# A change to a kernel

A Trainium2 kernel in raw Bass for eight cores. Each change is traced through the code before it is run; then its result is given, and at the end why.

## The inputs

From the reference program:

~~~python
D_MODEL = 1024
BATCH = 32
SEQ = 2048
DEPTH = 1
N_MEM = 256
DIL_PATTERNS = ((128, 1), (512, 4), (2048, 16))
N_DIL_GROUPS = len(DIL_PATTERNS)
DIL_HEADS = 8
DIL_HEAD_DIM = D_MODEL // 16
DIL_WIDTH = DIL_HEADS * DIL_HEAD_DIM
RET_HEADS = 4
RET_QK_DIM = D_MODEL // 16
RET_V_DIM = 2 * RET_QK_DIM
RET_QK_WIDTH = RET_HEADS * RET_QK_DIM
RET_V_WIDTH = RET_HEADS * RET_V_DIM
RET_CHUNK = 128
MEM_HEADS = 4
MEM_HEAD_DIM = D_MODEL // 8
MEM_WIDTH = MEM_HEADS * MEM_HEAD_DIM
N_BRANCHES = 3
D_FF = 2816
CONV_WIDTH = 3
NORM_EPS = 1e-6
MASK_VALUE = -1e30
DIL_COLS = N_DIL_GROUPS * 3 * DIL_WIDTH
RET_COLS = 2 * RET_QK_WIDTH + 2 * RET_V_WIDTH
IN_COLS = DIL_COLS + RET_COLS + MEM_WIDTH + N_BRANCHES * D_MODEL
kernel_name = "hybrid_dilated_retention_memory_block"
def setup_inputs(seed: int = 0) -> dict:
    key = jax.random.key(seed)
    ks = jax.random.split(key, 24)
    f32 = jnp.float32
    def normal(k, shape, scale):
        return jax.random.normal(k, shape, f32) * scale
    def gain(k, shape):
        return 1.0 + 0.02 * jax.random.normal(k, shape, f32)
    base_logit = jnp.log(jnp.exp2(5.0 + jnp.arange(RET_HEADS, dtype=f32)) - 1.0)
    ret_decay_logit = base_logit[None, None, :] + 0.1 * jax.random.normal(ks[6], (DEPTH, 2, RET_HEADS), f32)
    return {
        'x': normal(ks[0], (BATCH, SEQ, D_MODEL), 1.0),
        'mem': normal(ks[1], (BATCH, N_MEM, D_MODEL), 1.0),
        'norm1_g': gain(ks[2], (DEPTH, D_MODEL)),
        'w_in': normal(ks[3], (DEPTH, D_MODEL, IN_COLS), D_MODEL ** -0.5),
        'dil_q_norm_g': gain(ks[4], (DEPTH, N_DIL_GROUPS, DIL_HEAD_DIM)),
        'dil_k_norm_g': gain(ks[5], (DEPTH, N_DIL_GROUPS, DIL_HEAD_DIM)),
        'ret_decay_logit': ret_decay_logit,
        'ret_gn_g': gain(ks[7], (DEPTH, RET_V_WIDTH)),
        'mem_norm_g': gain(ks[8], (DEPTH, D_MODEL)),
        'w_mem_kv': normal(ks[9], (DEPTH, D_MODEL, 2 * MEM_WIDTH), D_MODEL ** -0.5),
        'mem_q_norm_g': gain(ks[10], (DEPTH, MEM_HEAD_DIM)),
        'mem_k_norm_g': gain(ks[11], (DEPTH, MEM_HEAD_DIM)),
        'w_branch_dil': normal(ks[12], (DEPTH, DIL_WIDTH, D_MODEL), DIL_WIDTH ** -0.5),
        'w_branch_ret': normal(ks[13], (DEPTH, RET_V_WIDTH, D_MODEL), RET_V_WIDTH ** -0.5),
        'w_branch_mem': normal(ks[14], (DEPTH, MEM_WIDTH, D_MODEL), MEM_WIDTH ** -0.5),
        'w_out': normal(ks[15], (DEPTH, D_MODEL, D_MODEL), D_MODEL ** -0.5),
        'norm2_g': gain(ks[16], (DEPTH, D_MODEL)),
        'w_ffn_in': normal(ks[17], (DEPTH, D_MODEL, 2 * D_FF), D_MODEL ** -0.5),
        'ffn_conv_w': normal(ks[18], (DEPTH, CONV_WIDTH, D_FF), CONV_WIDTH ** -0.5),
        'ffn_conv_b': normal(ks[19], (DEPTH, D_FF), 0.01),
        'w_ffn_out': normal(ks[20], (DEPTH, D_FF, D_MODEL), D_FF ** -0.5),
    }
~~~

## The kernel

This version passes the check below. Parts that the changes do not touch are left out, as marked.

~~~python
import numpy as np
from contextlib import ExitStack
import concourse.bass as bass
import concourse.mybir as mybir
from concourse.bass_utils import run_bass_kernel_spmd
F32 = mybir.dt.float32
BF16 = mybir.dt.bfloat16
AF = mybir.ActivationFunctionType
ALU = mybir.AluOpType
S = 2048
D = 1024
NCORES = 8
# ... lines 13 to 23 left out
P_DQG, P_DKG = 24, 27
# ... lines 25 to 30 left out
NP = 136
# ... lines 32 to 37 left out
class Prog:
    ENG = ("tensor", "vector", "scalar", "gpsimd", "sync")
    def __init__(self, nc, ctx):
        self.nc = nc
        self.ctx = ctx
        self.ops = []
        self.res = {}
        self.out_dmas = []
    def _r(self, key):
        if key not in self.res:
# ... lines 48 to 81 left out
    def ready(self, reads, writes):
        t = 0.0
        for d in self.deps(reads, writes):
            if self.ops[d]["t"] > t:
                t = self.ops[d]["t"]
        return t
    def emit(self):
# ... lines 89 to 97 left out
                    if o["eng"] == "tensor" or kind == 2:
# ... lines 99 to 105 left out
        for e in self.ENG:
            eng_sem[e] = self.ctx.enter_context(nc.semaphore("sem_" + e))
        dma_sem = {}
        dma_cnt = {}
        for i, o in enumerate(ops):
            if o["dma"] is not None:
                k = o["dma"]
                if k not in dma_sem:
                    dma_sem[k] = self.ctx.enter_context(nc.semaphore("dsem_%d" % len(dma_sem)))
# ... lines 115 to 118 left out
            elif needed[i]:
                eng_cnt[o["eng"]] += 1
                o["tok"] = (eng_sem[o["eng"]], eng_cnt[o["eng"]])
                o["inc"] = (eng_sem[o["eng"]], 1)
# ... lines 123 to 128 left out
        def run(e, name):
            waited = {}
            for i in by_eng[name]:
                o = ops[i]
                w = {}
                for d in o["deps"]:
                    sem, val = ops[d]["tok"]
                    key = id(sem)
                    if key not in w or w[key][1] < val:
                        w[key] = (sem, val)
                for key, (sem, val) in w.items():
                    if waited.get(key, 0) >= val:
                        continue
                    waited[key] = val
                    e.wait_ge(sem, val)
# ... lines 144 to 151 left out
        with nc.Block() as block:
            @block.tensor
            def _(e):
                run(e, "tensor")
            @block.vector
            def _(e):
                run(e, "vector")
            @block.scalar
            def _(e):
                run(e, "scalar")
            @block.gpsimd
            def _(e):
                run(e, "gpsimd")
            @block.sync
# ... lines 166 to 174 stand in the diff
        self.gen = gen
        self.lane = lane
        self.head = None
        self.ready = 0.0
class Lane:
    def __init__(self, name, items, width):
        self.name = name
        self.items = iter(items)
        self.width = width
        self.active = 0
class Op:
    def __init__(self, eng, fns, rd, wr, busy, lat=0.0, dma=None, is_out=False, tag=None):
        self.eng = eng
        self.fns = fns
        self.rd = rd
        self.wr = wr
        self.busy = busy
        self.lat = lat
        self.dma = dma
        self.is_out = is_out
        self.tag = tag
class Sched:
    RESERVE = 2
    def __init__(self, P):
        self.P = P
        self.free_t = {e: 0.0 for e in P.ENG}
        self.dma_t = 0.0
        self.tag = {}
        self.pools = {}
        self.pwait = {}
        self.done = set()
        self.cnts = {}
        self.twait = {}
        self.val = {}
        self.refs = {}
        self.heads = []
        self.queue = []
        self.alive = 0
    def lane(self, name, items, width):
        ln = Lane(name, items, width)
        self._fill(ln)
    def _fill(self, ln):
        while ln.active < ln.width:
            try:
                prio, gen = next(ln.items)
            except StopIteration:
                return
# ... lines 222 to 240 stand in the diff
                if pool != "ps":
                    break
            if hit is None:
                return
            ws.remove(hit)
            self.queue.append((hit[0], got[0] if hit[1] == 1 else got))
    def _advance(self, task, send):
        while True:
            try:
                it = task.gen.send(send)
            except StopIteration:
                self.alive -= 1
                if task.lane is not None:
                    task.lane.active -= 1
                    self._fill(task.lane)
                return
            send = None
            if isinstance(it, (Op, tuple)) and (isinstance(it, Op) or isinstance(it[0], Op)):
                task.head = it if isinstance(it, tuple) else (it,)
                task.ready = self.P.ready(task.head[0].rd, task.head[0].wr) + 0.06
                self.heads.append(task)
# ... lines 262 to 270 stand in the diff
                self.pools[it[1]].extend(it[2])
                self._grant(it[1])
            elif kind == "wait":
                if it[1] not in self.done:
                    self.twait.setdefault(it[1], []).append(task)
                    return
            elif kind == "set":
                self._set(it[1])
            elif kind == "cnt":
                c = self.cnts.get(it[1], 0) + 1
                self.cnts[it[1]] = c
                if c == it[2]:
                    self._set(it[1])
            elif kind == "spawn":
                self.alive += 1
                self.queue.append((Task(it[1], it[2], None), None))
            elif kind == "unref":
                self.refs[it[1]] -= 1
# ... lines 289 to 295 stand in the diff
    def _set(self, tok):
        self.done.add(tok)
        for t in self.twait.pop(tok, []):
            self.queue.append((t, None))
    def run(self):
        while True:
            while self.queue:
                t, s = self.queue.pop(0)
# ... lines 304 to 322 left out
            self.note(o.eng, s, s + o.busy, t, tuple(sorted(set(k for k, v in self.pwait.items() if v))))
            self.free_t[o.eng] = s + o.busy
            if o.dma is not None:
# ... lines 326 to 328 left out
                end = s + o.busy + o.lat
            self.P.commit(o.eng, o.fns, o.rd, o.wr, o.dma, o.is_out, end)
            t.head = None
# ... lines 332 to 339 stand in the diff
    return ("wait", tok)
def SET(*tok):
    return ("set", tok)
# ... lines 343 to 346 left out
def SPAWN(prio, gen):
    return ("spawn", prio, gen)
def _n(ap):
    n = 1
    for d in list(ap.shape)[1:]:
        n *= int(d)
    return n
def f_mm(out, lhsT, rhs, st, sp):
    return lambda e: e.matmul(out, lhsT=lhsT, rhs=rhs, start=st, stop=sp)
def f_tr(out, in_, ident):
    return lambda e: e.transpose(out=out, in_=in_, identity=ident)
def PE(fns, ns, rd, wr, tag="f"):
    return Op("tensor", fns, rd, wr, sum(max(n / 2400.0 + 0.0025, 0.055) for n in ns) * (0.55 if tag == "r" else 1.0), 0.17, tag=tag)
def ACT(out, in_, func, rd, wr, scale=1.0, bias=None, accum=None, tag=None):
    kw = {"out": out, "in_": in_, "func": func, "scale": scale}
    if bias is not None:
        kw["bias"] = bias
    if accum is not None:
        kw["accum_out"] = accum
    d = 0.17 + 0.00083 * _n(out) + (0.09 if bias is not None else 0.0)
    return Op("scalar", [lambda e: e.activation(**kw)], rd, wr, d - 0.07, 0.12, tag=tag)
def ACOPY(out, in_, rd, wr):
    return Op("scalar", [lambda e: e.copy(out=out, in_=in_)], rd, wr, 0.10 + 0.00083 * _n(out), 0.12)
# ... lines 370 to 375 stand in the diff
def TS(out, in0, s1, s2, op0, op1, rd, wr):
    def f(e):
        if op1 is None:
            return e.tensor_scalar(out=out, in0=in0, scalar1=s1, scalar2=s2, op0=op0)
        return e.tensor_scalar(out=out, in0=in0, scalar1=s1, scalar2=s2, op0=op0, op1=op1)
    return Op("vector", [f], rd, wr, 0.2 + _n(out) / 1920.0, 0.06)
def VCOPY(out, in_, rd, wr):
    return Op("vector", [lambda e: e.tensor_copy(out=out, in_=in_)], rd, wr, 0.157 + _n(out) / 960.0, 0.06)
# ... lines 384 to 389 left out
def DMA(eng, pairs, rd, wr, key, nbytes, is_out=False):
    def one(o, i):
        return lambda e: e.dma_start(out=o, in_=i)
    return Op(eng, [one(o, i) for o, i in pairs], rd, wr, (0.9 if eng == "gpsimd" else 0.08) * len(pairs),
              nbytes / 180e3, dma=key, is_out=is_out)
SEQ_US = 1300.0
def build(nseq=NSEQ):
# ... lines 397 to 413 left out
    with ExitStack() as ctx:
        P = Prog(nc, ctx)
        sc = Sched(P)
        def sb(name, shape, dt):
            return ctx.enter_context(nc.sbuf_tensor(name, list(shape), dt))
        par = sb("par", [128, NP], F32)
        cf = sb("cf", [128, 256], F32)
        cb = sb("cb", [128, 512], BF16)
        rc = sb("rc", [128, 1544], F32)
        lg = sb("lg", [128, 16], F32)
        st = sb("st", [128, 16], F32)
# ... lines 425 to 431 stand in the diff
        def avf(kb, n):
            o = int(kb * 512)
            return arena[:, o:o + 2 * n].bitcast(F32)
        def kk(kb, size):
# ... lines 436 to 453 stand in the diff
        ydil = av(68, 8192).rearrange("p (c t) -> p c t", c=4)
        def yk(base, c, tt):
            return [base + 4 * c + tt]
        rq, rk = av(52, 2048), av(56, 2048)
        rv = av(60, 4096).rearrange("p (n c) -> p n c", n=16)
        SA = [av(76, 2048).rearrange("p (n v) -> p n v", n=16), av(80, 2048).rearrange("p (n v) -> p n v", n=16)]
        SAk = [76, 80]
        dqs, dks = [av(84, 2048), av(88, 2048)], [av(92, 2048), av(96, 2048)]
        dvs = [av(100 + 6 * i, 3072).rearrange("p (n c) -> p n c", n=16) for i in range(2)]
# ... lines 463 to 468 stand in the diff
        merged = av(84, 16384).rearrange("p (c t) -> p c t", c=8)
        yT = av(36, 45056).rearrange("p (j t) -> p j t", j=NJ)
        ubuf = avf(142, 2050)
        cbuf = avf(151, 2048)
# ... lines 473 to 484 left out
        def pcol(i):
            return par[:, i:i + 1]
        def setup():
# ... lines 488 to 509 left out
            for ch in range(2):
                for dr in range(2):
                    yield ACT(xtab[dr][:, ch, :], t2.ap[:, 128 + 128 * dr:256 + 128 * dr], AF.Exp, t2.keys + ["lg"], ["rc"],
                              scale=lg[:, 8 + ch * 2 + dr:9 + ch * 2 + dr], tag="ln")
            yield ACT(gC, lg[:, 8:12], AF.Exp, ["lg"], ["rc"], scale=128.0, tag="ln")
            yield SET("setup")
        def setup_cb():
            yield DMA("gpsimd", [(cb[:], cst_d[:, 0:512])], [], ["cb"], "cb", 260e3)
        def setup_wv():
            wv32 = avf(68, 4096)
# ... lines 520 to 526 stand in the diff
            yield TS(mean, mean, 1.0 / 128, None, ALU.mult, None, [160], [160])
# ... lines 528 to 538 stand in the diff
                    yield WAIT("hT", 0, after)
                yield DMA(eng, pairs_fn(buf.ap), [] if after is None else hk(after), buf.keys if extra is None else buf.keys[0:1], buf.keys[0] if pl == "W" else "X%d" % buf.keys[0], nbytes)
                yield SET(*name)
                if extra is not None:
                    yield WAIT("wvc")
                    yield DMA("sync", extra[0](buf.ap), extra[1], [buf.keys[0] + "v"], buf.keys[0] + "v", extra[2])
                    yield SET(*name, "v")
            return gen()
# ... lines 547 to 550 left out
        def norm_tail(xb, xbk, tcol, gcol, dkeys, dst=None):
            dstT = hT if dst is None else dst
            bk = yield GET("ps", 1, True)
            pv = bk.ap[:].bitcast(BF16)
# ... lines 555 to 564 left out
        def proj(bk, w, wk, coff, rhs, rk_, n, m=128):
# ... lines 566 to 573 left out
        def add_seq(b):
            T0 = b * SEQ_US
            def a_task(t):
# ... lines 577 to 579 left out
                if b == 0:
                    xa = Buf(avf(84 + 4 * t, 1024), kk(84 + 4 * t, 4))
                else:
                    xa = yield GET("ax")
# ... lines 584 to 597 stand in the diff
            def start_rmd():
                if b > 0:
                    yield WAIT("F2done", b - 1)
# ... lines 601 to 604 left out
                    yield WAIT("wvc")
                for st_ in range(2):
                    yield MEMSET(dvs[st_][:, :, 64:128], 1.0, [], kk(100 + 6 * st_, 6))
# ... lines 608 to 614 stand in the diff
                yield WAIT("rmd", b)
                yield WAIT("hT", b, tt)
                yield WAIT("w", b, "rg")
                w = sc.val[("w", b, "rg")][1]
                bk = yield GET("ps")
                yield from proj(bk, wv8(w.ap, 512), w.keys, h * 128, hslice(tt), hk(tt), 512)
                yield ACT(yret[:, h, tt * 512:(tt + 1) * 512], bk.ap[:], AF.Silu, bk.keys, yk(36, h, tt), tag="silu")
# ... lines 622 to 658 left out
            def r_scan(ch, dr, g4):
# ... lines 660 to 666 left out
                ns = order[4 * g4:4 * g4 + 4]
                lo = min(ns)
                bk = yield GET("ps", 1, True)
                pv = bk.ap[:].bitcast(BF16)
# ... lines 671 to 679 left out
                fns = []
# ... lines 681 to 700 left out
                yield SET("scan", b, cb_, g4)
            def r_y(ch, tt):
                yield WAIT("scan", b, ch * 2, 3)
                yield WAIT("scan", b, ch * 2 + 1, 3)
                yield WAIT("gate", b)
                tsl = slice(tt * 512, (tt + 1) * 512)
# ... lines 707 to 713 stand in the diff
                bs = yield GET("ps", 2, True)
                fns = []
                for li in range(4):
                    for hh in range(2):
                        n = tt * 4 + li
                        hp = slice(hh * 64, (hh + 1) * 64)
                        fns.append(f_mm(bs[hh].ap[:, li * 128:(li + 1) * 128], rk[hp, n * 128:(n + 1) * 128], rq[hp, n * 128:(n + 1) * 128], True, True))
# ... lines 721 to 737 left out
                for hh in range(2):
                    h = 2 * ch + hh
                    ta = tas[hh]
                    yield PE([f_mm(by[hh].ap[:, li * 128:(li + 1) * 128], rv[:, tt * 4 + li, hh * 128:(hh + 1) * 128],
                                   ta.ap[:, li * 128:(li + 1) * 128], False, li == 3) for li in range(4)], [128] * 4,
                             ta.keys + kk(60 + 2 * tt, 2), by[hh].keys)
                    yield SQ(ta.ap, by[hh].ap[:], by[hh].keys, ta.keys)
                    bv = yield GET("ps", 1, True)
                    yield PE([f_mm(bv.ap[:], o128, ta.ap, True, True)], [512], ta.keys + ["cb"], bv.keys)
                    yield PUT("b16", ta)
                    rb = yield GET("r32")
                    yield from rstd(rb, bv.ap[:], bv.keys)
# ... lines 750 to 756 stand in the diff
                its = []
                for tt in range(4):
                    o = T0 + tb0 + (1.0 if ch == 0 else 8.0) * 7 * tt
                    its += [(o, r_qk(ch, 0, tt)), (o + 1, r_qk(ch, 1, tt)), (o + 2, r_v(ch, 2 * tt)), (o + 3, r_v(ch, 2 * tt + 1))]
# ... lines 761 to 767 stand in the diff
                mt32 = avf(112, 1024)
                mtk = kk(112, 4)
                for mt in range(2):
                    yield DMA("sync", [(mt32, mem_d[b, mt * 128:(mt + 1) * 128, :])], [], mtk, "memx", 524e3)
                    s_ = yield GET("st")
                    xb = yield GET("r32")
                    xbv = xb.ap.bitcast(BF16)
# ... lines 775 to 781 left out
                for h in range(4):
                    bk = yield GET("ps")
                    yield from proj(bk, wv8(wk_.ap, 512), wk_.keys, h * 128, [memnT[:, kc, :] for kc in range(8)], kk(88, 4), NMEM)
                    sq = yield GET("b16")
# ... lines 786 to 789 left out
                    rb = yield GET("r32")
# ... lines 791 to 808 left out
            def m_task(h, tt):
# ... lines 810 to 820 left out
                rb = yield GET("r32")
# ... lines 822 to 827 left out
                for mt in range(2):
                    bs = yield GET("ps", 1, True)
# ... lines 830 to 840 left out
                rb = yield GET("r32")
                yield ACT(rb.ap, bd.ap[:], AF.Ln, bd.keys, rb.keys, tag="ln")
                yield PUT("ps", bd)
                yield ACT(rb.ap, rb.ap, AF.Exp, rb.keys, rb.keys, scale=-1.0, tag="ln")
                yield TT(ymem[:, h, tt * 512:(tt + 1) * 512], bo.ap[:], rb.ap, ALU.mult, bo.keys + rb.keys, yk(52, h, tt))
                yield PUT("ps", bo)
                yield PUT("r32", rb)
# ... lines 848 to 854 stand in the diff
                st_ = u % 2
                yield WAIT("dmem", b)
                if u == 1:
# ... lines 858 to 864 left out
            def d_qk(u, which, tt):
                c, g = cgs[u]
                r = DIL[g][1]
                st_ = u % 2
                yield from d_pre(u)
                w = sc.val[("w", b, "d%d" % u)][1]
                dst = dqs[st_] if which == 0 else dks[st_]
                dk_ = kk((84 if which == 0 else 92) + 4 * st_, 4)
                dv_ = dst.rearrange("p (c i) -> p c i", c=r)
                gcol = (P_DQG if which == 0 else P_DKG) + g
# ... lines 875 to 893 stand in the diff
                r = DIL[g][1]
                nt = S // r // 128
                st_ = u % 2
                yield from d_pre(u)
                w = sc.val[("w", b, "d%d" % u)][1]
                wv = wv8(w.ap, 384)
                bk = yield GET("ps")
                for li in range(4):
                    ti = q4 * 4 + li
                    cl, m = divmod(ti, nt)
                    t0 = cl + r * 128 * m
                    tts = sorted(set((t0 + r * i) // 512 for i in (0, 127))) if r < 16 else [0, 1, 2, 3]
                    yield PE([f_mm(bk.ap[:, li * 128:(li + 1) * 128], hT[:, kc, t0:t0 + r * 127 + 1:r], wv[:, kc, 256:384], kc == 0, kc == 7)
                              for kc in range(8)], [140] * 8, w.keys + [("hT", x) for x in tts], bk.keys)
                yield UNREF("w", b, "d%d" % u)
                yield EVICT(dvs[st_][:, q4 * 4:(q4 + 1) * 4, :].rearrange("p n (b c) -> p n b c", b=3)[:, :, 0:3:2, :],
                            bk.ap[:].rearrange("p (n b c) -> p n b c", n=4, b=2), bk.keys, kk(100 + 6 * st_, 6))
                yield PUT("ps", bk)
                yield CNT(4, "v", b, u)
            its, its2 = [], []
            for u in range(12):
# ... lines 915 to 924 stand in the diff
                nt = S // r // 128
                if nt == 1:
                    return [(cl, None) for cl in range(0, r, 4)]
                return [(cl, m) for cl in range(r) for m in range(0, nt, 2)]
            def d_s(u, i):
                c, g = cgs[u]
                r = DIL[g][1]
                nsub = S // r
                nt = nsub // 128
                st_ = u % 2
                yield WAIT("qk", b, u)
                if u == 0:
                    yield WAIT("mpre", b)
# ... lines 938 to 945 stand in the diff
                    for k4 in range(4):
                        for hh in range(2):
                            hp = slice(hh * 64, (hh + 1) * 64)
                            cs = slice((cl + k4) * 128, (cl + k4 + 1) * 128)
                            fns.append(f_mm(bs[hh].ap[:, k4 * 128:(k4 + 1) * 128], dk[hp, cs], dq[hp, cs], True, True))
                            ns.append(128)
                else:
                    for ii in range(2):
                        m = m0 + ii
                        x0, x1 = (64 if m == 0 else 0), (192 if m == nt - 1 else 256)
                        if m == 0:
                            lo = 64
                        if m == nt - 1:
                            hi = 448
                        q0 = cl * nsub + 128 * m - 64
                        for hh in range(2):
                            hp = slice(hh * 64, (hh + 1) * 64)
                            fns.append(f_mm(bs[hh].ap[:, ii * 256 + x0:ii * 256 + x1], dk[hp, cl * nsub + 128 * m:cl * nsub + 128 * (m + 1)],
# ... lines 964 to 983 stand in the diff
                r = DIL[g][1]
                nsub = S // r
                nt = nsub // 128
                st_ = u % 2
                dv = dvs[st_]
                dvk = kk(100 + 6 * st_, 6)
                yield WAIT("v", b, u)
                units = d_units(u)
                vsl = (slice(0, 128), slice(64, 192))
                evs = []
                prev = None
                def ev_gen(bn, views, avs, pre):
                    for tok in pre:
                        yield WAIT(*tok)
                    for hh in range(2):
                        if g == 0:
                            yield VCOPY(avs[hh], views[hh], bn[hh].keys, acck[hh])
                        else:
                            yield TT(avs[hh], avs[hh], views[hh], ALU.add, bn[hh].keys + acck[hh], acck[hh])
                        yield PUT("ps", bn[hh])
                    yield CNT(4, "ev", b, u)
                pre = []
                if g > 0:
                    pre.append(("ev", b, u - 1))
                elif c > 0:
                    pre.append(("norm", b, c - 1))
                pr = DT + UP * (u + 1) - 20
                bn = None
# ... lines 1012 to 1056 stand in the diff
                    yield SPAWN(pr, d_norm(c, u))
            def d_norm(c, u):
                yield WAIT("ev", b, u)
                if c >= 2:
                    yield WAIT("ydone", b, 1)
                for q in range(4):
                    sl = slice(q * 512, (q + 1) * 512)
                    rb = yield GET("r32")
# ... lines 1065 to 1072 stand in the diff
            for u in range(12):
                nu = len(d_units(u))
                for i in range(nu):
                    its.append((DT + UP * (u + 1) - 30 + UP * i / nu, d_s(u, i)))
                its2.append((DT + UP * (u + 1) - 25, d_pv(u)))
            sc.lane("Ds", its, 3)
            sc.lane("Dv", its2, 1)
            GT = T0 + 545
            ybs = ((ydil, 68), (yret, 36), (ymem, 52))
            def g_task(oc, tt):
# ... lines 1083 to 1088 left out
                tsl = slice(tt * 512, (tt + 1) * 512)
                ms = None
                for bi in (1, 2, 0):
# ... lines 1092 to 1099 left out
                    yb, base = ybs[bi]
# ... lines 1101 to 1104 left out
                    if bi == 1:
                        ms = sg
# ... lines 1107 to 1116 left out
            def o_load(t):
# ... lines 1118 to 1120 left out
                kb = 116 + 4 * t if t < 6 else 36 + 4 * (t - 6)
# ... lines 1122 to 1126 left out
            def o_task(t):
# ... lines 1128 to 1142 left out
                xb = yield GET("xb")
# ... lines 1144 to 1209 left out
            its, its2, its3 = [], [], []
# ... lines 1211 to 1252 left out
            def wa(name, fn, nbytes, refs, t, **kw):
                wl.append((T0 + t, wload(("w", b, name), fn, nbytes, refs, **kw)))
# ... lines 1255 to 1264 left out
            def ldd(u):
# ... lines 1266 to 1270 left out
                wa("d%d" % u, f, 1.57e6, 12, 60 + 37 * u, after=2 if b == 0 and u == 0 else None)
            def ldg(oc):
                def f(ap):
                    v = wv8(ap, 384)
# ... lines 1275 to 1281 stand in the diff
            wa("mk", cols8(w_kv[:, 0:512], 512), 2.1e6, 1, 50, after=None if b else 3)
            wa("mv", cols8(w_kv[:, 512:1024], 512), 2.1e6, 1, 51)
            for u in range(12):
                if u:
# ... lines 1286 to 1317 left out
        build.last = (max(o["t"] for o in P.ops), dict(sc.free_t))
# ... lines 1319 to 1360 left out
    for ch in range(2):
        for dr in range(2):
# ... lines 1363 to 1389 left out
~~~

## The check

Each version is built for the chip and then run in the instruction-level simulator with its race detector on. The run must end, and the outputs must be finite and agree with the reference within bounds. A version can fail by a data race, a semaphore race, a deadlock, NaN or inf, wrong values, a read of memory that it has not written, or a refusal by the build. The simulator fills memory that was never written with NaN and refuses most reads of bytes that still belong to an earlier tile.

## Change 1, to the kernel above

~~~diff
--- before.py
+++ after.py
@@ -166,9 +166,11 @@
             def _(e):
                 run(e, "sync")
 class Buf:
-    def __init__(self, ap, keys):
+    def __init__(self, ap, keys, num=0, base=None):
         self.ap = ap
         self.keys = keys
+        self.num = num
+        self.base = self if base is None else base
 class Task:
     def __init__(self, prio, gen, lane):
         self.prio = prio
@@ -222,19 +224,39 @@
             ln.active += 1
             self.alive += 1
             self.queue.append((Task(prio, gen, ln), None))
-    def _try_get(self, pool, n, short):
+    def _try_get(self, pool, n, short, adj=False):
         fr = self.pools[pool]
         need = n if (pool != "ps" or short) else n + self.RESERVE
         if len(fr) < need:
             return None
-        return [fr.pop(0) for _ in range(n)]
+        if pool != "ps":
+            return [fr.pop(0) for _ in range(n)]
+        free = {x.num: x for x in fr}
+        got = []
+        if adj:
+            for x in fr:
+                if x.num % 2 == 0 and x.num + 1 in free:
+                    got = [x, free[x.num + 1]]
+                    break
+            if not got:
+                return None
+        else:
+            for _ in range(n):
+                now = self.free_t["tensor"]
+                x = min((y for y in fr if y not in got),
+                        key=lambda y: (max(self.P.ready([], y.keys) - now, 0.0), (y.num ^ 1) in free))
+                got.append(x)
+                del free[x.num]
+        for x in got:
+            fr.remove(x)
+        return got
     def _grant(self, pool):
         ws = self.pwait.get(pool)
         while ws:
             ws.sort(key=lambda x: x[0].prio)
             hit = None
             for w in ws:
-                got = self._try_get(pool, w[1], w[2])
+                got = self._try_get(pool, w[1], w[2], w[3])
                 if got is not None:
                     hit = w
                     break
@@ -262,9 +284,9 @@
                 return
             kind = it[0]
             if kind == "get":
-                pool, n, short = it[1], it[2], it[3]
+                pool = it[1]
                 ws = self.pwait.setdefault(pool, [])
-                ws.append((task, n, short))
+                ws.append((task,) + it[2:])
                 self._grant(pool)
                 return
             if kind == "put":
@@ -289,7 +311,7 @@
                 if self.refs[it[1]] == 0:
                     pool, buf = self.val[it[1]]
                     if pool is not None:
-                        self.pools[pool].append(buf)
+                        self.pools[pool].append(buf.base)
                         self._grant(pool)
     def note(self, *a):
         pass
@@ -332,8 +354,8 @@
             self._advance(t, None)
         if self.alive:
             raise RuntimeError("%d tasks never ended, waiting for %s and %s" % (self.alive, list(self.twait), [k for k, v in self.pwait.items() if v]))
-def GET(pool, n=1, short=False):
-    return ("get", pool, n, short)
+def GET(pool, n=1, short=False, adj=False):
+    return ("get", pool, n, short, adj)
 def PUT(pool, *bufs):
     return ("put", pool, list(bufs))
 def WAIT(*tok):
@@ -370,6 +392,9 @@
 def TT(out, in0, in1, op, rd, wr, fast=False):
     return Op("vector", [lambda e: e.tensor_tensor(out=out, in0=in0, in1=in1, op=op)], rd, wr,
               0.157 + _n(out) / (1920.0 if fast else 960.0), 0.06)
+def GTT(out, in0, in1, op, rd, wr, fast=False):
+    return (TT(out, in0, in1, op, rd, wr, fast),
+            Op("gpsimd", [lambda e: e.tensor_tensor(out=out, in0=in0, in1=in1, op=op)], rd, wr, 0.2 + _n(out) / 700.0, 0.1))
 def STT(out, in0, scalar, in1, op0, op1, rd, wr):
     return Op("vector", [lambda e: e.scalar_tensor_tensor(out=out, in0=in0, scalar=scalar, in1=in1, op0=op0, op1=op1)],
               rd, wr, 0.2 + _n(out) / 960.0, 0.06)
@@ -425,7 +450,8 @@
         hT = sb("hT", [128, 8, S], BF16)
         NKB = 167
         arena = sb("arena", [128, NKB * 512], BF16)
-        psb = [ctx.enter_context(nc.psum_tensor("ps%d" % i, [128, 512], F32)) for i in range(8)]
+        psp = [ctx.enter_context(nc.psum_tensor("ps%d" % i, [128, 1024], F32)) for i in range(4)]
+        psb = [psp[i // 2][:, 512 * (i % 2):512 * (i % 2) + 512] for i in range(8)]
         def av(kb, n):
             o = int(kb * 512)
             return arena[:, o:o + n]
@@ -436,18 +462,21 @@
             return list(range(int(kb), int(kb + size)))
         def pool(name, kb, size, n, view):
             sc.pools[name] = [Buf(view(kb + i * size), kk(kb + i * size, size)) for i in range(n)]
-        sc.pools["ps"] = [Buf(psb[i], ["ps%d" % i]) for i in range(8)]
-        sc.pools["W"] = [Buf(av(9 * i, 4608), ["w%d" % i, "w%dv" % i]) for i in range(4)]
+        sc.pools["ps"] = [Buf(psb[i], ["ps%d" % i], i) for i in range(8)]
+        sc.pools["W"] = [Buf(av(9 * i, 4608), ["w%d" % i, "w%dv" % i], i) for i in range(4)]
+        sc.pools["sq"] = [Buf(av(9 * i + 8, 512), [9 * i + 8]) for i in range(4)]
         pool("X", 124, 8, 2, lambda o: av(o, 4096))
-        pool("r32", 142, 2, 5, lambda o: avf(o, 512))
-        pool("b16", 152, 1, 10, lambda o: av(o, 512))
-        pool("P", 128, 1, 6, lambda o: av(o, 512))
+        pool("r32", 142, 2, 7, lambda o: avf(o, 512))
+        pool("b16", 156, 1, 6, lambda o: av(o, 512))
+        pool("P", 128, 2, 3, lambda o: av(o, 1024))
         pool("ax", 142, 4, 3, lambda o: avf(o, 1024))
         pool("x2", 154, 2, 4, lambda o: avf(o, 512))
         pool("xb", 162, 2, 2, lambda o: av(o, 1024))
+        sc.pools["xb0"] = [Buf(av(kb, 1024), kk(kb, 2)) for kb in (162, 164, 148, 150)]
         sc.pools["st"] = [Buf(st[:, i:i + 1], ["st%d" % i]) for i in range(4)]
         pp = [[avf(162 + 0.5 * (2 * d + i), 128) for i in range(2)] for d in range(2)]
         ppk = [["pp%d%d" % (d, i) for i in range(2)] for d in range(2)]
+        sc.pools["sq2"] = [Buf(av(162, 512), [162] + ppk[0]), Buf(av(163, 512), [163] + ppk[1]), Buf(av(166, 512), [166])]
         eps = st[:, 15:16]
         yret = av(36, 8192).rearrange("p (c t) -> p c t", c=4)
         ymem = av(52, 8192).rearrange("p (c t) -> p c t", c=4)
@@ -463,6 +492,7 @@
         acc = [avf(112, 2048), avf(120, 2048)]
         acck = [kk(112, 8), kk(120, 8)]
         etab = [av(134 + 0.5 * i, 256) for i in range(12)]
+        etb = av(134, 3072).rearrange("p (e i) -> p e i", e=12)
         memnT = av(88, 2048).rearrange("p (k t) -> p k t", k=8)
         mk = av(164, 1024).rearrange("p (h t) -> p h t", h=4)
         mv = av(140, 1024).rearrange("p (m c) -> p m c", m=2)
@@ -520,7 +550,7 @@
             wk_ = kk(68, 16)
             v4 = wv32.rearrange("p (k h n) -> p k h n", k=8, h=4)
             mean = avf(160, 32)
-            yield WAIT("xload", 3)
+            yield WAIT("xload", 11)
             yield DMA("sync", [(wv32.rearrange("p (k n) -> p k n", k=8), rows(w_in[:, C_RET + 512:C_RET + 1024]))], [], wk_, "wv32", 2.1e6)
             m3 = mean.rearrange("p (k h) -> p k h", k=8)
             yield Op("vector", [lambda e: e.tensor_reduce(out=m3, in_=v4, op=ALU.add, axis=mybir.AxisListType.X)], wk_, [160], 4.5, 0.06)
@@ -528,11 +558,13 @@
             yield TT(v4, v4, m3.unsqueeze(3).to_broadcast([128, 8, 4, 128]), ALU.subtract, wk_ + [160], wk_)
             yield DMA("gpsimd", [(rows(wvc_d), wv32.rearrange("p (k n) -> p k n", k=8))], wk_, ["wvc"], "wvc", 1.05e6)
             yield SET("wvc")
-        def wload(name, pairs_fn, nbytes, refs, pl="W", eng="gpsimd", pre=None, extra=None, after=None):
+        def wload(name, pairs_fn, nbytes, refs, pl="W", eng="gpsimd", pre=None, extra=None, after=None, whole=False):
             def gen():
                 if pre is not None:
                     yield WAIT(*pre)
                 buf = yield GET(pl)
+                if whole:
+                    buf = Buf(buf.ap, buf.keys + [9 * buf.num + 8], buf.num, buf)
                 sc.val[name] = (pl, buf)
                 sc.refs[name] = refs
                 if after is not None:
@@ -584,14 +616,14 @@
                 yield DMA("sync", [(xa.ap, x_d[b, t * 128:(t + 1) * 128, :])], [], xa.keys, ("ax%d" % xa.keys[0]) if b else "ox%d" % t, 524e3)
                 if b == 0:
                     yield SET("xload", t)
-                xb = yield GET("xb")
+                xb = yield GET("xb" if b else "xb0")
                 s_ = yield GET("st")
                 yield from norm_head(xa.ap, xa.keys, xb.ap, xb.keys, s_)
                 if b > 0:
                     yield PUT("ax", xa)
                 yield PUT("st", s_)
                 yield from norm_tail(xb.ap, xb.keys, t * 128, P_N1G, hk(t // 4))
-                yield PUT("xb", xb)
+                yield PUT("xb" if b else "xb0", xb)
                 yield CNT(4, "hT", b, t // 4)
                 yield CNT(16, "Adone", b)
             sc.lane("A", [(T0 - 160 + 9 * t, a_task(t)) for t in range(16)], 3 if b else 16)
@@ -608,7 +640,7 @@
                 yield MEMSET(av(128, 3072), 0.0, [], kk(128, 6))
                 yield SET("dmem", b)
                 for i in range(12):
-                    yield ACT(etab[i], cf[:, :], AF.Exp, ["cf"], [134 + i // 2], scale=-(2.0 ** (i - 8)), tag="ln")
+                    yield ACT(etab[i], cf[:, :], AF.Exp, ["cf"], [134 + i // 2], scale=-(2.0 ** (3 - i)), tag="ln")
                 yield SET("etab", b)
             sc.lane("rmd", [(T0, start_rmd())], 1)
             def r_gate(h, tt):
@@ -707,7 +739,7 @@
                 qx = []
                 for dr in range(2):
                     q_ = yield GET("b16")
-                    yield TT(q_.ap.rearrange("p (n i) -> p n i", n=4), rq[:, tsl].rearrange("p (n i) -> p n i", n=4),
+                    yield GTT(q_.ap.rearrange("p (n i) -> p n i", n=4), rq[:, tsl].rearrange("p (n i) -> p n i", n=4),
                              xtab[dr][:, ch, :].unsqueeze(1).to_broadcast([128, 4, 128]), ALU.mult, [52 + tt, "rc"], q_.keys)
                     qx.append(q_)
                 by = yield GET("ps", 2)
@@ -750,7 +782,7 @@
                     yield PUT("ps", bv)
                     yield STT(rb.ap, by[hh].ap[:], pcol(P_GNG + h), rb.ap, ALU.mult, ALU.mult, by[hh].keys + rb.keys + ["par"], rb.keys)
                     yield PUT("ps", by[hh])
-                    yield TT(yret[:, h, tsl], rb.ap, yret[:, h, tsl], ALU.mult, rb.keys + yk(36, h, tt), yk(36, h, tt))
+                    yield GTT(yret[:, h, tsl], rb.ap, yret[:, h, tsl], ALU.mult, rb.keys + yk(36, h, tt), yk(36, h, tt))
                     yield PUT("r32", rb)
                 yield CNT(4, "ydone", b, ch)
             for ch, tb0 in ((0, 0.0), (1, 200.0)):
@@ -761,7 +793,7 @@
                 sc.lane("Rp", its, 3)
                 tb1 = T0 + tb0 + 62
                 for dr in range(2):
-                    sc.lane("Rs", [(tb1 + 9 * g4, r_scan(ch, dr, g4)) for g4 in range(4)], 2)
+                    sc.lane("Rs", [(tb1 + 16 * g4, r_scan(ch, dr, g4)) for g4 in range(4)], 2)
                 sc.lane("Ry", [(tb1 + 40 + 24 * tt, r_y(ch, tt)) for tt in range(4)], 1)
             def m_pre():
                 yield WAIT("dmem", b)
@@ -848,7 +880,7 @@
                 yield CNT(16, "mdone", b)
             sc.lane("M", [(T0 + 300 + 9 * (4 * h + tt), m_task(h, tt)) for h in range(4) for tt in range(4)], 3)
             cgs = [(c, g) for c in range(4) for g in range(3)]
-            UP = 37.0
+            UP = 36.0
             DT = T0 + 60
             def d_init(u):
                 c, g = cgs[u]
@@ -875,19 +907,25 @@
                 bk = yield GET("ps")
                 yield from proj(bk, wv8(w.ap, 384), w.keys, which * 128, hslice(tt), hk(tt), 512)
                 yield UNREF("w", b, "d%d" % u)
-                sq = yield GET("b16")
+                qf = yield GET("r32")
+                if u >= 10:
+                    yield WAIT("ydone", b, 1)
+                sqp = "sq2" if u >= 10 else "sq"
+                sq = yield GET(sqp)
                 yield SQ(sq.ap, bk.ap[:], bk.keys, sq.keys)
+                yield Op("vector", [lambda e: e.tensor_scalar(out=qf.ap, in0=bk.ap[:], scalar1=pcol(gcol), scalar2=None, op0=ALU.mult)],
+                         bk.keys + ["par"], qf.keys, 0.69, 0.06)
+                yield PUT("ps", bk)
                 b2 = yield GET("ps", 1, True)
                 yield PE([f_mm(b2.ap[:], bd64, sq.ap, True, True)], [512], sq.keys + ["cb"], b2.keys)
-                yield PUT("b16", sq)
+                yield PUT(sqp, sq)
                 rb = yield GET("r32")
                 yield from rstd(rb, b2.ap[:], b2.keys)
                 yield PUT("ps", b2)
                 i0, ni = (512 * tt) // r, 512 // r
-                yield STT(dv_[:, :, i0:i0 + ni], bk.ap[:].rearrange("p (i c) -> p c i", c=r), pcol(gcol),
-                          rb.ap.rearrange("p (i c) -> p c i", c=r), ALU.mult, ALU.mult, bk.keys + rb.keys + ["par"], dk_)
-                yield PUT("ps", bk)
-                yield PUT("r32", rb)
+                yield GTT(dv_[:, :, i0:i0 + ni], qf.ap.rearrange("p (i c) -> p c i", c=r), rb.ap.rearrange("p (i c) -> p c i", c=r), ALU.mult,
+                          qf.keys + rb.keys, dk_)
+                yield PUT("r32", rb, qf)
                 yield CNT(8, "qk", b, u)
             def d_v(u, q4):
                 c, g = cgs[u]
@@ -915,10 +953,9 @@
                 o = DT + UP * u
                 its2.append((o, d_init(u)))
                 for i in range(4):
-                    its += [(o + 6 * i, d_qk(u, 0, i)), (o + 6 * i + 2.5, d_qk(u, 1, i))]
-                its += [(o + 26 + 2.5 * i, d_v(u, i)) for i in range(4)]
+                    its += [(o + 8.5 * i, d_qk(u, 0, i)), (o + 8.5 * i + 2.5, d_qk(u, 1, i)), (o + 8.5 * i + 5, d_v(u, i))]
             sc.lane("Di", its2, 2)
-            sc.lane("Dp", its, 4)
+            sc.lane("Dp", its, 3)
             def d_units(u):
                 c, g = cgs[u]
                 r = DIL[g][1]
@@ -938,8 +975,9 @@
                     yield WAIT("etab", b)
                 cl, m0 = d_units(u)[i]
                 dq, dk = dqs[st_], dks[st_]
-                ps2 = yield GET("P", 2)
-                bs = yield GET("ps", 2, True)
+                pp_ = yield GET("P")
+                bs = yield GET("ps", 2, True, True)
+                bs2 = psp[bs[0].num // 2]
                 fns, ns = [], []
                 lo, hi = 0, 512
                 if nt == 1:
@@ -964,20 +1002,20 @@
                                             dq[hp, q0 + x0:q0 + x1], True, True))
                             ns.append(x1 - x0)
                 yield PE(fns, ns, kk(84 + 4 * st_, 4) + kk(92 + 4 * st_, 4), bs[0].keys + bs[1].keys, tag="r")
-                for hh in range(2):
-                    p_ = ps2[hh]
-                    yield ACT(p_.ap[:, lo:hi], bs[hh].ap[:, lo:hi], AF.Exp, bs[hh].keys, p_.keys, scale=0.125, tag="ln")
-                    yield PUT("ps", bs[hh])
-                    ei = 7 - (2 * c + hh) + 2 * g
-                    et = etab[ei]
-                    ek = [134 + ei // 2]
-                    if nt == 1:
-                        yield TT(p_.ap.rearrange("p (k i) -> p k i", k=4), p_.ap.rearrange("p (k i) -> p k i", k=4),
-                                 et[:, 64:192].unsqueeze(1).to_broadcast([128, 4, 128]), ALU.mult, p_.keys + ek, p_.keys, fast=True)
-                    else:
-                        yield TT(p_.ap.rearrange("p (k i) -> p k i", k=2), p_.ap.rearrange("p (k i) -> p k i", k=2),
-                                 et[:, :].unsqueeze(1).to_broadcast([128, 2, 256]), ALU.mult, p_.keys + ek, p_.keys, fast=True)
-                sc.val[("P", b, u, i)] = ps2
+                p3 = pp_.ap.rearrange("p (h x) -> p h x", h=2)
+                s3 = bs2[:, :].rearrange("p (h x) -> p h x", h=2)
+                yield ACT(p3[:, :, lo:hi], s3[:, :, lo:hi], AF.Exp, bs[0].keys + bs[1].keys, pp_.keys, scale=0.125, tag="ln")
+                yield PUT("ps", *bs)
+                ei = 4 + 2 * c - 2 * g
+                ek = kk(134 + ei // 2, 1)
+                if nt == 1:
+                    p4 = pp_.ap.rearrange("p (h k i) -> p h k i", h=2, k=4)
+                    e4 = etb[:, ei:ei + 2, 64:192].unsqueeze(2).to_broadcast([128, 2, 4, 128])
+                else:
+                    p4 = pp_.ap.rearrange("p (h k i) -> p h k i", h=2, k=2)
+                    e4 = etb[:, ei:ei + 2, :].unsqueeze(2).to_broadcast([128, 2, 2, 256])
+                yield GTT(p4, p4, e4, ALU.mult, pp_.keys + ek, pp_.keys, fast=True)
+                sc.val[("P", b, u, i)] = pp_
                 yield SET("P", b, u, i)
             def d_pv(u):
                 c, g = cgs[u]
@@ -1012,45 +1050,47 @@
                 for i, (cl, m0) in enumerate(units):
                     yield WAIT("P", b, u, i)
                     pcur = sc.val[("P", b, u, i)]
+                    pv = [pcur.ap[:, 512 * hh:512 * hh + 512] for hh in range(2)]
                     if nt == 1:
                         bn = yield GET("ps", 2)
                         for hh in range(2):
-                            yield PE([f_mm(bn[hh].ap[:, k4 * 128:(k4 + 1) * 128], dv[:, cl + k4, vsl[hh]], pcur[hh].ap[:, k4 * 128:(k4 + 1) * 128], True, True)
-                                      for k4 in range(4)], [128] * 4, pcur[hh].keys + dvk, bn[hh].keys)
-                        yield PUT("P", *pcur)
+                            yield PE([f_mm(bn[hh].ap[:, k4 * 128:(k4 + 1) * 128], dv[:, cl + k4, vsl[hh]], pv[hh][:, k4 * 128:(k4 + 1) * 128], True, True)
+                                      for k4 in range(4)], [128] * 4, pcur.keys + dvk, bn[hh].keys)
+                        yield PUT("P", pcur)
                         yield SPAWN(pr, ev_gen(bn, [bn[h].ap[:].rearrange("p (k i) -> p k i", k=4) for h in range(2)],
                                                [acc[h].rearrange("p (i c) -> p c i", c=r)[:, cl:cl + 4, :] for h in range(2)], pre))
                         continue
-                    pieces = []
-                    for q0 in range(0, nsub, 512):
-                        G = q0 // 512
-                        pc = [(q0, 64, 4 * G)] + [(128 * j - 64, 128, j) for j in range(4 * G + 1, 4 * G + 4)] + [(q0 + 448, 64, 4 * G + 4)]
-                        for ix, (qs, n, j) in enumerate(pc):
-                            ms = [m for m in (j - 1, j) if 0 <= m < nt]
-                            if max(ms) // 2 == m0 // 2:
-                                pieces.append((qs, n, ms, G, ix == 0, ix == 4))
-                    for (qs, n, ms, G, first, last) in pieces:
-                        if first:
-                            bn = yield GET("ps", 2)
+                    G = m0 // 4
+                    def acc_ops(bank, G, tiles, open_, close):
+                        q0 = 512 * G
                         for hh in range(2):
-                            fns = []
-                            ks = []
-                            for ix, m in enumerate(ms):
-                                pb = pcur if m // 2 == m0 // 2 else prev
-                                col = (m % 2) * 256 + qs - (128 * m - 64)
-                                fns.append(f_mm(bn[hh].ap[:, qs - 512 * G:qs - 512 * G + n], dv[:, cl * nt + m, vsl[hh]], pb[hh].ap[:, col:col + n],
-                                                ix == 0, ix == len(ms) - 1))
-                                ks += pb[hh].keys
-                            yield PE(fns, [n] * len(fns), ks + dvk, bn[hh].keys)
-                        if last:
-                            q0 = 512 * G
+                            fns, ns, ks = [], [], []
+                            for ix, (m, pb, lo, hi) in enumerate(tiles):
+                                col = 512 * hh + (m % 2) * 256 + q0 + lo - (128 * m - 64)
+                                fns.append(f_mm(bank[hh].ap[:, lo:hi], dv[:, cl * nt + m, vsl[hh]], pb.ap[:, col:col + hi - lo],
+                                                open_ and ix == 0, close and ix == len(tiles) - 1))
+                                ns.append(hi - lo)
+                                ks += pb.keys
+                            yield PE(fns, ns, ks + dvk, bank[hh].keys)
+                        if close:
                             asl = slice(cl + r * q0, cl + r * (q0 + 511) + 1, r)
-                            yield SPAWN(pr, ev_gen(bn, [bn[h].ap[:] for h in range(2)], [acc[h][:, asl] for h in range(2)], pre))
+                            yield SPAWN(pr, ev_gen(bank, [bank[h].ap[:] for h in range(2)], [acc[h][:, asl] for h in range(2)], pre))
+                    if m0 % 4 == 0:
+                        if G > 0:
+                            yield from acc_ops(bn, G - 1, [(m0, pcur, 448, 512), (m0 - 1, prev, 320, 512)], False, True)
+                        bn = yield GET("ps", 2)
+                        tiles = [(m0, pcur, 0, 192)] + ([(m0 - 1, prev, 0, 64)] if G > 0 else [])
+                    else:
+                        tiles = [(m0, pcur, 192, 448), (m0 - 1, prev, 64, 320)]
+                    last = m0 + 2 == nt
+                    if last:
+                        tiles += [(m0 + 1, pcur, 320, 448), (m0 + 1, pcur, 448, 512)]
+                    yield from acc_ops(bn, G, tiles, m0 % 4 == 0, last)
                     if prev is not None:
-                        yield PUT("P", *prev)
+                        yield PUT("P", prev)
                     prev = pcur
                     if m0 + 2 == nt:
-                        yield PUT("P", *pcur)
+                        yield PUT("P", pcur)
                         prev = None
                 yield SET("attn", b, u)
                 if g == 2:
@@ -1065,8 +1105,8 @@
                     yield ACT(rb.ap[0:64, :], acc[0][64:128, sl], AF.Ln, acck[0][2 * q:2 * q + 2], rb.keys, tag="ln")
                     yield ACT(rb.ap[64:128, :], acc[1][0:64, sl], AF.Ln, acck[1][2 * q:2 * q + 2], rb.keys, tag="ln")
                     yield ACT(rb.ap, rb.ap, AF.Exp, rb.keys, rb.keys, scale=-1.0, tag="ln")
-                    yield TT(ydil[0:64, c, sl], acc[0][0:64, sl], rb.ap[0:64, :], ALU.mult, acck[0][2 * q:2 * q + 2] + rb.keys, yk(68, c, q))
-                    yield TT(ydil[64:128, c, sl], acc[1][64:128, sl], rb.ap[64:128, :], ALU.mult, acck[1][2 * q:2 * q + 2] + rb.keys, yk(68, c, q))
+                    yield GTT(ydil[0:64, c, sl], acc[0][0:64, sl], rb.ap[0:64, :], ALU.mult, acck[0][2 * q:2 * q + 2] + rb.keys, yk(68, c, q))
+                    yield GTT(ydil[64:128, c, sl], acc[1][64:128, sl], rb.ap[64:128, :], ALU.mult, acck[1][2 * q:2 * q + 2] + rb.keys, yk(68, c, q))
                     yield PUT("r32", rb)
                 yield SET("norm", b, c)
             its, its2 = [], []
@@ -1275,7 +1315,7 @@
                     wb = ap[:, 3072:4608].rearrange("p (q k n) -> p q k n", q=3, k=4)
                     return [(v[:, :, bi * 128:(bi + 1) * 128], rows(w_in[:, C_GATE + bi * 1024 + oc * 128:C_GATE + bi * 1024 + (oc + 1) * 128]))
                             for bi in range(3)] + [(wb[:, bi], rows(ws[:, oc * 128:(oc + 1) * 128])) for bi, ws in enumerate((w_bd, w_br, w_bm))]
-                wa("g%d" % oc, f, 2.36e6, 4, 545 + 31 * oc)
+                wa("g%d" % oc, f, 2.36e6, 4, 545 + 31 * oc, pre=("qk", b, 9), whole=True)
             ldp(0)
             wa("rg", cols8(w_in[:, C_RET + 1024:C_RET + 1536], 512), 2.1e6, 16, 20, after=None if b else 1)
             ldd(0)
~~~

### Trace

1. Hunks in order.
- `Buf` gains `num`, `base`; `_try_get`, `_grant`, `GET` gain `adj`; `unref` returns `buf.base`.
- `GTT`: pair of vector or gpsimd `tensor_tensor`.
- PSUM: four [128,1024] tensors `psp`, eight half views `psb`.
- Pools: new `sq` (KiB 8, 17, 26, 35), `sq2` (162, 163, 166), `xb0` (162, 164, 148, 150); `r32` 142–155, `b16` 156–161, `P` 3×2 KiB at 128–133; view `etb`.
- `setup_wv` waits `xload` 11; `wload` gains `whole`; `a_task` uses `xb0` for b=0.
- `etab` scale 2^(3−i).
- `r_y`, `d_norm`: TT becomes GTT. Priorities and lane widths change.
- `d_qk`: `qf`, `sq`/`sq2`, early `PUT("ps", bk)`.
- `d_s`: adjacent banks, one Exp, one GTT.
- `d_pv`: `acc_ops` with one `start` per bank.
- `g%d` loads: `pre=("qk", b, 9), whole=True`.

2. `adj`. `got = [x, free[x.num + 1]]` with x even, so `bs[0]`, `bs[1]` are the halves of `psp[num // 2]`. 4 × 4096 B is 16 KiB per partition, the same total. `s3[:, :, lo:hi]` reads two banks in one ACT; the Trainium skill, Advanced Engine Details and Errata, states that trn2 allows this. Both bank keys are in `rd`. Each matmul output stays inside a 512-column half.

3. GTT operands. Does any sit in PSUM, which GpSimd cannot touch? `q_`, `rq`, `xtab`, `rb`, `yret`, `qf`, `dv_`, `p4`, `etb`, `acc`, `ydil` are all SBUF; the `ev_gen` TT on `views` stays vector. Gpsimd-to-gpsimd ordering depends on lines 89–105, left out; the printed exemption names `"tensor"` or `kind == 2`. Whether the builder takes the 4-dim broadcast `e4` is not printed.

4. `etb` index. Old: `ei = 7 - (2c+hh) + 2g`, scale −2^(ei−8) = −2^(2g−2c−hh−1). New: index 4+2c−2g+hh, scale −2^(3−index) = −2^(2g−2c−hh−1). Equal. Range: c=0,g=2 gives 0..1; c=3,g=0 gives 10..11. `ei` is even, so both tables lie in KiB 134+ei/2, the key `ek`.

5. P outside lo:hi. The GTT reads all 1024 columns while Exp writes 64:512 or 0:448. `MEMSET(av(128, 3072), 0.0, ...)` covers KiB 128–133, the whole new pool, before `dmem`. Stale columns are finite and multiplied by tables ≤ 1 if `cf` ≥ 0, which is left out. Step 6 tests whether matmuls read them.

6. `acc_ops`, nt=16. Tile m covers queries 128m−64..128m+191; col = (m%2)·256 + q0 + lo − (128m−64), plus 512·hh.
- m0=0: (0, 0:192), col 64..255, start. Inside lo=64.
- m0=2: (2, 192:448) col 0..255; (1, 64:320) col 256..511 of `prev`.
- m0=4: closes G=0 with (4, 448:512) col 0..63 and (3, 320:512) col 256..447. Opens G=1 with (4, 0:192), col 512−448=64, and (3, 0:64), col 256+512−320=448..511.
- m0=14, last, G=3: (14,192:448), (13,64:320), (15,320:448) col 256+1856−1856=256..383, (15,448:512) col 384..447, inside hi=448.
- nt=4: m0=0, then m0=2 is last with the same four tiles, m=3 ending at col 447.
Each column range receives the tiles of the old `ms`: 0:64 from m−1,m; 64:192 tiles 0,1; 192:320 tiles 1,2; 320:448 tiles 2,3; 448:512 tiles 3,4; at the ends, 0:64 of G=0 gets tile 0 alone and 448:512 of the last G tile nt−1 alone, as `0 <= m < nt` had it.

7. Written-bits. The Trainium skill, PSUM — Partial Sum Buffer, states that the first flag clears the bits of the whole bank and later matmuls overwrite where clear and add where set. `open_ and ix == 0` is the only start per bank, all 128 partitions. Do some matmuls span mixed bits? (1, 64:320) is issued after (0, 0:192) and (2, 192:448): all set, adds. (2, 192:448): all clear, overwrites. (4, 448:512): clear; then (3, 320:512): all set. In the last unit (15, 320:448) is set and (15, 448:512) clear, which the split separates. Every matmul sees uniform bits, and matmuls complete in program order. `stop` falls on the last matmul before `ev_gen`. Sums are right.

8. `d_qk` bank `bk`. `SQ` and the vector `tensor_scalar` both read `bk`. The PSUM page warns that a ScalarE read and a VectorE read of one bank collide. Before the change the STT followed SQ through `sq`, `b2`, `rb`; now no data chain links them, and both list `bk.keys` only in `rd`. The engine of `SQ` and the rule of `deps` for "ps" keys (lines 48–81, 384–389) are left out, so the printed lines neither close nor prove this. The lambda's `qf`, `bk`, `gcol` are locals of one generator call, never rebound. `qf = bk·g` in fp32, then times `rb`, equals the old STT.

9. `sq` inside W slots. Slot i spans KiB 9i..9i+8; `sq` is the last KiB, key int 9i+8. `d` weights use 8×384=3072 elements, 512-wide ones 4096, so KiB 8 is spare; only `g` uses 3072:4608. Its `whole` buffer carries key 9·num+8 and, with `extra` None, the DMA writes `buf.keys`, so it follows earlier `sq` readers. `pre=("qk", b, 9)` with `sq` used only for u<10 means no `sq` write during `g` use, if the earlier u complete before it; `d_pre` is left out. The next batch's `sq` write follows `g` readers if they list `w.keys`. `buf.base` restores the plain buffer. Shapes of `ldp` and the FFN weights are left out.

10. `sq2`. 162 and 163 alias `pp`, and carry `ppk` keys; `WAIT("ydone", b, 1)` puts them after the scans. `mk` is 164–165, untouched. KiB 166 is below NKB=167 and is written by SQ before the PE reads it. `xb` of the next batch shares int keys 162/163, but holding intervals rely on line 577–579, left out.

11. `xb0` 148–151 lies in `ax` (unused for b=0) and `r32` slots 3, 4. An `r32` user could take KiB 148 while an `a_task` holds it; `r_gate` waits only `hT` of tt. `xa` for b=0 occupies 84+4t up to 147, which suggests `rmd` waits for `Adone` in lines 601–604, left out. `setup` buffer `t2` is not printed.

12. Deadlock over slots. `r32` has 7; Dp width 3 holds at most 2 each = 6, leaving one for r_y, m_task, d_norm, which release without waiting on Dp; other users of `r32` are not counted here. For u≥10 Dp holds `bk` and `qf` while waiting for `ydone`: 3 banks. r_y needs `by` 2 (non-short, 4 free) plus `bs` 2; `d_pv` holds up to 2 and waits on a P from `d_s` needing an adjacent pair. This can be tight, but `ydone` 1 is prioritised near T0+374, before u=10 at T0+420. `P` with 3 buffers: `prev`, `pcur`, one in flight, as the old 6 halves. `g` loads waiting on `qk` 9 hold no slot; `d10`, `d11` sort earlier (430, 467 < 545). `xload` 11 is set for b=0, and `wv32` 68–83 is clear of `xa`.

13. Weighing. Indices, tables and accumulation flags trace correct, and no certain fault shows in the printed lines. The riskiest new access is the `tensor_scalar` read of `bk` beside `SQ`, a possible bank conflict whose ordering lies in the unprinted `deps`; next are the `sq` aliasing, closed by `pre=("qk", b, 9), whole=True`, and bank starvation. The forecast is a pass, with a data race as the likeliest alternative.

Verdict before the run: it passes the check (chance of passing: 57 in 100).

### Result

The version failed with a data race.

~~~text
RaceCondition: Serialization hazard (Pool instruction with Q7 core 4 reading SBUF partitions 64-79 then Pool instruction with Q7 core 0 reading SBUF partitions 64-79): the earlier instruction is Pool instruction #74 and engine Pool is only synchronized with Pool instructions through #73 when the current instruction issues; two Q7 cores both reading, or both writing, the same 16 SBUF partitions at the same time can corrupt data and hang the Pool engine (seen on trn2 hardware). Make the Pool engine wait for the earlier instruction's completion before it issues the current one.
Earlier instruction:
I-57074 :  PL TensorTensor out=[dt.bfloat16@arena_set+44032:[[85504, 128], [1, 512]]] in=[dt.float32@arena_set+38400:[[42752, 128], [1, 512]], dt.float32@arena_set+37376:[[42752, 128], [1, 512]]] op=AluOpType.mult  update:S[sem_gpsimd]++1
Current instruction:
I-57077 :  PL TensorTensor out=[dt.bfloat16@arena_set+5509120:[[85504, 64], [1, 512]]] in=[dt.float32@arena_set+2766848:[[42752, 64], [1, 512]], dt.float32@arena_set+2772992:[[42752, 64], [1, 512]]] op=AluOpType.mult  update:S[sem_gpsimd]++1
~~~

## Trying a fix

The message names a hazard between Q7 cores, not a data dependence. I-57074 starts at partition 0 with 128 partitions, so core 4 reads 64-79. It is the product in `d_qk`: 44032/512 is KiB 86, `dqs[0]` at `tt` 2, and its float inputs are KiB 150 and 146. I-57077 starts at partition 64: 5509120 - 64*85504 = 36864, KiB 72, `ydil` with `c` 1, `q` 0. Its inputs are KiB 120, `acc[1]`, and 144, an `r32` slot. Counted from that start, core 0 serves 64-79. The tiles are disjoint, so no key orders the pair. Change 1 set this off with `GTT` on `ydil[64:128, c, sl]`. A repair must keep partial operands that start off partition 0 from Pool. The other printed `GTT` calls start at partition 0, the `ydil[0:64, c, sl]` line included. One full-width product cannot serve, since the halves lie in different `acc` tiles.

~~~diff
--- before.py
+++ after.py
@@ -1107,5 +1107,5 @@
                     yield ACT(rb.ap, rb.ap, AF.Exp, rb.keys, rb.keys, scale=-1.0, tag="ln")
                     yield GTT(ydil[0:64, c, sl], acc[0][0:64, sl], rb.ap[0:64, :], ALU.mult, acck[0][2 * q:2 * q + 2] + rb.keys, yk(68, c, q))
-                    yield GTT(ydil[64:128, c, sl], acc[1][64:128, sl], rb.ap[64:128, :], ALU.mult, acck[1][2 * q:2 * q + 2] + rb.keys, yk(68, c, q))
+                    yield TT(ydil[64:128, c, sl], acc[1][64:128, sl], rb.ap[64:128, :], ALU.mult, acck[1][2 * q:2 * q + 2] + rb.keys, yk(68, c, q))
                     yield PUT("r32", rb)
                 yield SET("norm", b, c)
~~~

With `TT` the upper half runs on the vector engine as before the change, and every printed Pool `tensor_tensor` starts at partition 0, so core k always serves the same 16 partitions. No slot or byte moves; the keys still order the two halves. The schedule shifts, which may alter which banks are granted. The `sq2` pool, the `whole` loads and the next batch may hide a second fault. A pass is more likely than not. Chance of passing: 71 in 100.

The patched version passed the check.

The run confirms that moving the `64:128` product back to the vector engine suffices; the patched version was not run on a chip. It cures the fault and keeps the `ydil[0:64, c, sl]` product as `GTT`. It gives up the Pool option for the upper half. "A repair must keep partial operands that start off partition 0 from Pool" is too strong: the message itself offers a wait for the earlier instruction's completion. The try's "core k always serves the same 16 partitions" covers only the printed calls: Pool instructions may also stand in left-out lines, and for those the text has only the pass.

## Why change 1 failed

The cores are counted from the operand's start partition.

The two products share no key, so `run` has no dependence from which to emit a wait between them. In the kernel before the change both `d_norm` products were `TT` on the vector engine, which has no Q7 cores.

The message reports corruption and hangs on trn2.

The trace in hindsight. Step 3 stopped short. Of the operands' placement it asked only "Does any sit in PSUM, which GpSimd cannot touch?", listed `acc` and `ydil` as SBUF, and set the rest aside with "Gpsimd-to-gpsimd ordering depends on lines 89–105, left out". It did not check start partitions or Pool neighbours on unrelated buffers, though the printed `d_norm` hunk shows a start at partition 64. The Trainium skill's GPSIMD Engine Reference warns that consecutive Pool instructions are no barrier between the cores, which pointed there.

Step 13's forecast of a pass was false, and it ranked the `tensor_scalar` read of `bk` beside `SQ` first among the risks. The patched version keeps both lines and passes, so they did not cause this failure; that pass settles nothing about the chip. The counts of steps 4, 6 and 12 recount correctly. Step 11's "`r_gate` waits only `hT` of tt" is false, since the printed `r_gate` also waits for `rmd` and for the `rg` weights; this had no part in the failure.

To carry over. When a change lets an elementwise op run on gpsimd, check each moved operand's start partition as well as its memory. Two Pool ops whose operands start at different partitions can put different Q7 cores on the same 16 partitions. On unrelated buffers, key-based dependency tracking adds no wait for such a pair, and if the two cores both read, or both write, those partitions, the checker reports a race unless Pool has waited for the earlier one, or drained, for another reason. A wait for the earlier op's completion, or another engine for one of the two, removes it.
